# A change to a kernel

A Trainium2 kernel in raw Bass. Each change is traced through the code before it is run; then its result is given, and at the end why.

## The inputs

From the reference program:

~~~python
D_MODEL = 1024
BATCH = 1
SEQ = 512
DEPTH = 2
GRID_W = 64
D_MIX = D_MODEL
ATTN_WIDTH = D_MIX // 2
SSD_WIDTH = D_MIX - ATTN_WIDTH
HEAD_DIM = 64
N_Q_HEADS = ATTN_WIDTH // HEAD_DIM
N_KV_HEADS = 2
KV_WIDTH = N_KV_HEADS * HEAD_DIM
Q_BLOCK = 128
ROPE_THETA = 10000.0
ROPE_AXIS_DIM = HEAD_DIM // 2
SSD_HEAD_DIM = 64
SSD_HEADS = SSD_WIDTH // SSD_HEAD_DIM
SSD_GROUPS = 2
D_STATE = 128
D_CONV = 5
CONV_PAD = D_CONV // 2
CHUNK = 128
CONV_CH = SSD_WIDTH + 2 * SSD_GROUPS * D_STATE
DT_MIN = 0.001
DT_MAX = 0.1
D_IN_PROJ = ATTN_WIDTH + 2 * KV_WIDTH + SSD_WIDTH + CONV_CH + 2 * SSD_HEADS
D_FF = -(-8 * D_MODEL // (3 * 256)) * 256
EPS = 1e-6
DEPTH_2 = 1
HG_HEADS = 8
HG_HEAD_DIM = 128
HG_WIDTH = HG_HEADS * HG_HEAD_DIM
HG_CHUNK = 64
LRU_WIDTH = D_MODEL
LRU_HEADS = 8
LRU_HEAD_DIM = LRU_WIDTH // LRU_HEADS
LRU_CONV = 4
LRU_C = 8.0
CONV_WIDTH = D_MODEL
CONV_KERNEL = 31
N_BRANCH = 3
D_FF_2 = 2816
_first_inputs = second_inputs
_narrow_inputs = second_inputs
def setup_inputs(seed=0):
    out = dict(first_inputs(seed))
    for name, value in second_inputs(seed + 1).items():
        if name != "x":
            out[name + "_2"] = value
    return out
def setup_inputs(seed=0):
    import zlib
    import numpy as np
    out = dict(_drawn_inputs(seed))
    spreads = {}
    factors = {'q_norm_w': 8.0,
     'k_norm_w': 8.0,
     'cv_dw_b_2': 3.15,
     'cv_ln_g_2': 5.155,
     'cv_ln_b_2': 5.108}
    for name, (base, spread) in spreads.items():
        noise = np.random.default_rng([zlib.crc32(name.encode()), seed]).standard_normal(out[name].shape)
        drawn = base * np.exp(spread * noise) if base else spread * noise
        out[name] = __import__('jax').numpy.asarray(drawn.astype(out[name].dtype))
    for name, factor in factors.items():
        out[name] = (out[name] * factor).astype(out[name].dtype)
    return out
~~~

## The kernel

This version passes the check below. Parts that the changes do not touch are left out, as marked.

~~~python
import numpy as np
import concourse.bass as bass
from concourse import mybir
F32 = mybir.dt.float32
F32R = mybir.dt.float32r
U8 = mybir.dt.uint8
ALU = mybir.AluOpType
ACT = mybir.ActivationFunctionType
AX = mybir.AxisListType.X
P = 128
T = 512
D = 1024
DT = 8
FT = 22
NH = 8
CH = 4
RAW = 4
SPL = 4
LOOK = 3
SLOT = 1024
PARTS = (range(0, 11), range(11, 22))
PART = 11
DOWN = (((0, 6), (6, 5)), ((11, 6), (17, 5)))
SEVEN = range(4, FT, 2)
PRODUCTS = ((0, 0, True), (1, 0, True), (2, 0, True), (0, 1, False), (0, 0, False), (1, 0, False), (2, 0, False))
HALVES = (slice(0, T // 2), slice(T // 2, T))
LEVELS = (1, 2, 4, 8, 16, 32, 64)
LAST = len(LEVELS) + 2
TAPS = 31
MIX_PART = {"hf": 1024, "hq": 0, "hg": 3072, "ca": 6144, "cb": 7168}
MIX_ORDER = [(what, j + i) for j in range(0, 6, 2) for group in (("hf",), ("hq",), ("hg",), ("ca", "cb")) for i in range(2) for what in group]
MIX_ORDER += [(what, j) for group in (("hf", "hq", "hg"), ("ca", "cb")) for j in (6, 7) for what in group]
IN_ORDER = (4, 0, 10, 11, 12, 13, 14, 15, 1, 2, 3, 16, 17)
TOKEN_COLUMNS = np.concatenate([np.arange(768, 1280), np.arange(640, 768), np.arange(2304, 2320)])
WIDE = 400
RESCALED = ({(5, 3): 0, (6, 0): 2, (7, 1): 4, (7, 3): 6}, {(3, 2): 0, (5, 1): 2, (6, 0): 4, (7, 3): 6})
SPLIT_SUMS = (5, 7)
TINY = 2.0 ** -63
NORM_FFN = (1, 3, 5, 7)
ADD_FFN = (1, 3, 4, 6)
ADD_SCALE = (1.0, 1.0, 1.0, 1.0, 0.5, 1.0, 0.5)
AFTER_FFN = {2: 0, 5: 1, 6: 2, 8: 3}
AFTER_NORM = {1: 2, 3: 5, 5: 6, 7: 8}
TOKEN_NORM = (0, 2, 6)
GROUP = {
    **dict.fromkeys(["xT", "bT", "zT", "pT"], "turn"),
    **dict.fromkeys(["add", "hadd", "padd"], "add"),
    **dict.fromkeys(["uhi", "snap"], "uhi"),
    **dict.fromkeys(["gs", "dd", "ww", "cc"], "gs"),
    **dict.fromkeys(["scale", "ss", "sd", "tsum"], "scale"),
    **dict.fromkeys(["xscale", "hscale"], "xscale"),
    **dict.fromkeys(["sum", "hsum", "rmm", "romm", "cmm", "mean"], "ones"),
    **dict.fromkeys(["acc", "slo"], "acc"),
    **dict.fromkeys(["shi", "sq", "hsq", "rsq", "rosq", "csq", "sv"], "square"),
    **dict.fromkeys(["root", "hroot", "rroot", "roroot", "croot"], "rooted"),
    **dict.fromkeys(["hlo", "flo", "ylo", "yls", "sslo", "tlo"], "xlow"),
    **dict.fromkeys(["hhi", "fhi", "yhi", "yhs", "sshi", "thi"], "xhigh"),
}
def plan():
    s = []
    def fm(name, i, c0, rows=((0, DT),)):
        for r0, nr in rows:
            s.append((name, i, r0, nr, c0, P))
    def tm(name, i, c0):
        for r0 in range(0, DT, 2):
            s.append((name, i, r0, 2, c0, 512))
# ... lines 67 to 79 left out
    def ffn(a, b):
        for part, down in zip(PARTS, DOWN):
            for j in part:
                fm(a, 0, j * P)
                fm(a, 0, 2816 + j * P)
            for j in range(DT):
                fm(b, 0, j * P, down)
# ... lines 87 to 99 left out
    def branch(x):
        for j in range(8):
            fm(m, 0, 8192 + x * D + j * P)
            fm("w_branch_2", x, j * P)
# ... lines 104 to 126 left out
SIGNALS = (
# ... lines 128 to 137 left out
TIMES = {
# ... lines 139 to 157 left out
    "yhs": (("act", 1.0438),), "mu": (("act", 2.44),), "csq": (("act", 0.124),), "croot": (("act", 1.7419),),
    "cvsilu": (("act", 0.71467),), "low": (("dve", 1.23),), "ulo": (("dve", 0.80699),), "scale": (("dve", 1.192),),
    "hlo": (("dve", 0.39186),), "acc": (("dve", 0.38239),), "gs": (("dve", 1.005),), "mul": (("dve", 0.64242),),
    "flo": (("dve", 0.21674),), "add": (("dve", 2.5532),), "xscale": (("dve", 0.48202),), "conv": (("dve", 3.2),),
# ... lines 162 to 165 left out
    "gyb": (("dve", 2.0358),), "zout": (("dve", 0.35826),), "yz": (("act", 0.58785), ("dve", 0.93762),),
    "max": (("dve", 0.7),), "nrm": (("dve", 0.2),), "prs": (("act", 0.86353),), "yv": (("act", 0.37204), ("dve", 0.46663),),
    "hv": (("dve", 0.39296),), "cu": (("dve", 0.71489),), "rf": (("dve", 0.72479),), "tots": (("dve", 1.8794),),
    "up": (("dve", 0.46316),), "pick": (("dve", 0.38827),), "spread": (("act", 0.61122),), "half": (("act", 1.2432),),
# ... lines 170 to 173 left out
    "cc": (("dve", 0.95),), "sv": (("act", 1.4),), "ss": (("dve", 1.8),), "sd": (("dve", 1.25), ("act", 1.4)), "sshi": (("act", 1.03),),
    "sslo": (("dve", 1.23),), "tsum": (("dve", 3.0),), "thi": (("act", 1.03),), "tlo": (("dve", 1.23),), "padd": (("dve", 2.5532),), "hadd": (("dve", 0.48237),), "hsq": (("act", 0.63007),), "hsum": (("pe", 0.51453),),
    "hroot": (("act", 1.5269),), "hscale": (("dve", 0.75962),), "yls": (("dve", 0.24215),), "cen": (("dve", 1.2194),),
    "cscale": (("dve", 0.59131),),
}
DELAY = {"v": 0.38043, "zsilu": 0.77358, "pace1": 0.37491, "pace2": 6.0781, "turned": 0.81963, "sums": 0.30369, "ss": 1.401,
         "hsum": 0.075925, "picked": 0.55886, "lru": 5.6906, "sq": 0.27228, "third": 0.17664, "merged": 0.20081, "until": 0.087442}
MAIN_BANKS = (4, 6, 7)
HANDOVER = 0.17528
LOG_EXP = "natural_log_exp_and_others"
FUNCTIONS = {
# ... lines 185 to 189 left out
AHEAD = 1.409
PR_OF = [i % 3 if i < 8 else (3, 4, 2, 0, 1)[(i - 8) % 5] for i in range(4 * NH)]
PR_BEFORE = {i: max(k for k in range(i) if PR_OF[k] == PR_OF[i]) for i in range(4 * NH) if PR_OF[i] in PR_OF[:i]}
TOKEN_BLOCKS = (((0, 0), (1, 0), (2, 0), (3, 0)), ((0, 1), (0, 2), (0, 3), (1, 1)),
                ((1, 2), (1, 3), (2, 1), (3, 1)), ((2, 2), (3, 2), (2, 3), (3, 3)))
class Order:
    def __init__(self):
# ... lines 197 to 201 left out
        self.bank, self.after = {}, {}
# ... lines 203 to 205 left out
        self.used = 0
        self.slot_of, self.final, self.low, self.rhs, self.token = {}, {}, {}, {}, {}
        self.first, self.pair_of, self.product_end, self.products = {}, {}, {}, 0
        self.tokens = 0
        self.x = {}
        self.x_now = [("xload", j) for j in range(DT)]
        self.chains, self.filler, self.pace = [], [], 0.1
    def add(self, *step):
        group = GROUP.get(step[0], step[0])
        self.count[group] = self.n[step] = self.count.get(group, 0) + 1
        self.steps.append(step)
        t = self.now
        if FUNCTIONS.get(step[0], self.functions) != self.functions:
            self.functions = FUNCTIONS[step[0]]
            self.engine_end["act"] += 1.28
        for engine, us in TIMES.get(step[0], ()):
            t = self.engine_end[engine] = max(t, self.engine_end[engine]) + us
            if engine == "pe":
                self.now = t
            t += HANDOVER
        self.end[step] = t
        return step
    def take(self, key, ring="main"):
        self.run(lambda: any(b not in self.held for b in self.ring[ring]))
        b = min((b for b in self.ring[ring] if b not in self.held), key=lambda b: self.bank_end[b])
        self.held.add(b)
        self.bank[key], self.after[key] = b, self.emptied[b]
    def free(self, key, *evictions):
        b = self.bank[key]
        self.held.discard(b)
        self.emptied[b] = list(evictions)
        self.bank_end[b] = max(self.end[step] for _, step in evictions)
    def load(self):
        if self.next_load < len(self.slots):
            self.add("load", self.next_load)
            self.next_load += 1
    def advance(self, look=LOOK):
        while self.next_split < min(self.next_slot + look, self.used + SPL, len(self.slots)):
            k = self.next_split
            self.next_split += 1
            self.spawn(self.split(k, self.add("high", k)))
    def split(self, k, high):
        yield from self.until(high)
        self.low[k] = self.add("low", k)
        self.load()
    def slot(self, name, i, r0, c0):
        k = self.next_slot
        self.next_slot += 1
        s = self.slots[k]
        assert s[:3] + (s[4],) == (name, i, r0, c0), (s, name, i, r0, c0)
        self.advance()
        self.run(lambda: k in self.low)
        return k
    def release(self):
        self.used += 1
        self.advance()
    def spawn(self, chain):
        self.chains.append([self.now, chain])
    def resume(self, chain):
        got = next(chain[1], "end")
        if got == "end":
            self.chains = [c for c in self.chains if c is not chain]
        else:
            chain[0] = self.end[got] if isinstance(got, tuple) else self.now + got
    def beat(self):
        while any(c[0] <= self.now for c in self.chains):
            self.resume(min(self.chains, key=lambda c: c[0]))
            self.fill(self.now)
        self.fill(self.now)
    def fill(self, time):
        while self.filler and self.engine_end["dve"] <= time + AHEAD:
            got = next(self.filler[0], "end")
            if got == "end":
                self.filler.pop(0)
            elif got == "later":
                return
    def drain(self):
        while self.filler:
            got = next(self.filler[0], "end")
            if got == "end":
                self.filler.pop(0)
            elif got == "later":
                self.now += 0.5
    def run(self, ready=None):
        while self.chains and not (ready and ready()):
            chain = min(self.chains, key=lambda c: c[0])
            if chain[0] > self.now:
                self.fill(chain[0])
                self.now = max(self.now, chain[0])
            self.resume(chain)
    def until(self, *steps):
        while any(self.end.get(s, self.now + 1) > self.now for s in steps):
            yield 0.1
    def added(self, *steps):
        while any(s not in self.n for s in steps):
            yield 0.1
    def room(self, count=1, ring="side"):
        while sum(b not in self.held and self.bank_end[b] <= self.now for b in self.ring[ring]) < count:
            yield 0.1
    def product(self, p, rhs, name, i, c0, rows=((0, DT),)):
# ... lines 306 to 331 left out
    def product_tokens(self, p, rhs, name, i, c0, rescaled=None):
# ... lines 333 to 335 left out
        for r0 in range(0, DT, 2):
            k = self.slot(name, i, r0, c0)
            self.slot_of[p, r0] = k
            for c in range(CH):
                self.add("trow", p, r0, c)
                self.chunk(p, c)
                self.beat()
                if rescaled and (r0 // 2, c) in rescaled:
                    self.rescale(rhs[1], p, rescaled[r0 // 2, c])
        self.final[p] = k
    def chunk(self, p, c):
        if c == CH - 1:
            self.release()
        else:
            self.tokens += 1
            self.token[p, c] = self.tokens
    def tokens_taken(self, l):
        z, dt = ("z", l), self.add("dt", l)
        yield DELAY["v"]
        v = self.add("v", l)
        for c in (2, 3, 0, 1):
            yield DELAY["zsilu"]
            self.free((*z, c), ("act_zsilu", self.add("zsilu", l, c)))
            if c % 2:
                self.free((*z, "rest", c // 2), ("act_zsilu", ("zsilu", l, c)), ("act_v", v), ("act_dt", dt))
    def product_wide(self, p, rhs, name, i, c0, rescaled):
# ... lines 362 to 366 left out
        for r in range(DT):
            k = self.slot(name, i, r, c0)
            self.slot_of[p, r] = k
            early = r == 0 and p[1] == 0
            for c in range(CH if early else 0):
                self.add("zhigh", p, r, c)
# ... lines 373 to 379 left out
    def rescale(self, m, p, r0):
        self.run(lambda: ("root", m) in self.n)
        for j in (r0, r0 + 1):
            self.x["scale", m, j] = self.x_now[j]
            self.add("scale", m, j)
        for j in (r0, r0 + 1):
            self.after["hhi", m, j] = (p, j if (p, j) in self.slot_of else r0)
            self.add("hhi", m, j)
        for j in (r0, r0 + 1):
            self.add("hlo", m, j)
    def new_x(self, m, j):
        x = self.x_now[j]
        if m != 8:
            self.x["uhi", m, j] = self.x["ulo", m, j] = x
            self.add("uhi", m, j)
        self.x["sq", m, j] = x
        self.add("sq", m, j)
        if m != 8:
            self.add("ulo", m, j)
        if j > 0 and (m, j) != (8, DT - 1):
            self.add("acc", m, j)
    def sum_ahead(self):
        yield ("acc", 8, DT - 2)
        yield from self.room(2)
        self.take(("sum", 8, 0), "side")
        self.take(("sum", 8, 1), "side")
        self.add("sumx", 8)
# ... lines 407 to 422 left out
    def spill(self, i):
        self.x["spill", i] = list(self.x_now)
        self.add("spill", i)
    def restore(self, i):
        for j in range(DT):
            self.x_now[j] = self.add("back", i, j)
    def add_to_x(self, a, m, j):
        self.x["add", a, j] = self.x_now[j]
        self.x_now[j] = self.add("add", a, j)
        self.free(("out", a, j), ("dve_add", self.x_now[j]))
        self.new_x(m, j)
        if m == 8 and j == DT - 2:
            self.spawn(self.sum_ahead())
    def ffn(self, f, gate, up, down, i, up0):
        m = NORM_FFN[f]
        for pair in SEVEN:
            at_ = self.slots.index((gate, i, 0, DT, pair * P, P))
            self.pair_of[at_] = self.pair_of[at_ + 1] = (f, pair)
        self.x["sv", f] = list(self.x_now)
        self.advance(SPL)
        self.spawn(self.mean_square(m))
        self.product_group(("U", m), [(("gate", f, 0), gate, i, 0), (("up", f, 0), up, i, up0)])
# ... lines 445 to 447 left out
        for part, rows in zip(PARTS, DOWN):
            for j in part:
                if j + 1 in SEVEN:
                    self.spawn(self.weight_sums(f, j + 1))
                if j in SEVEN:
                    self.seven(f, gate, up, i, up0, j)
                else:
                    self.eight(f, gate, up, i, up0, j)
                self.add("fhi", f, j)
                self.add("flo", f, j)
                if m == 5 and 5 <= j < 5 + DT // 2:
                    self.run(lambda: ("sd", f) in self.n)
                    for t in (2 * j - 10, 2 * j - 9):
# ... lines 461 to 464 left out
            for j in range(DT):
                if part is not PARTS[-1]:
                    self.product(("part", f, j), ("F", f), down, i, j * P, rows)
                    self.x["padd", f, j] = self.x_now[j]
# ... lines 469 to 475 left out
    def eight(self, f, gate, up, i, up0, j):
        m = NORM_FFN[f]
        if j > 0:
            self.product(("gate", f, j), ("U", m), gate, i, j * P)
        self.free(("gate", f, j), ("dve_gs", self.add("gs", f, j)))
        self.add("silu", f, j)
        if j > 0:
            self.product(("up", f, j), ("U", m), up, i, up0 + j * P)
        self.free(("up", f, j), ("dve_mul", self.add("mul", f, j)))
    def seven(self, f, gate, up, i, up0, j):
        keys = ("seven", f, j, 0), ("seven", f, j, 1), ("seven", f, j, 2)
        for key in keys:
            self.take(key)
        slots = self.slot(gate, i, 0, j * P), self.slot(up, i, 0, up0 + j * P)
        self.slot_of["seven", f, j] = slots
        self.run(lambda: ("tlo", f, j, 1) in self.n)
        for u in range(7):
            for r in range(4):
                self.add("srow", f, j, u, r)
                if r == 3:
                    if u in (4, 6):
                        self.release()
                    else:
                        self.products += 1
                        self.product_end[f, j, u] = self.products
                self.beat()
            if u == 0 or u == 2:
                self.add("snap", f, j, u // 2)
            elif u == 1:
                self.add("dd", f, j)
            elif u == 5:
                self.add("ww", f, j)
                self.free(keys[0], ("dve_gs", self.add("gs", f, j)))
                self.add("silu", f, j)
        self.free(keys[1], ("dve_gs", ("gs", f, j)))
        self.free(keys[2], ("dve_gs", self.add("cc", f, j)))
        self.add("mul", f, j)
    def combined(self, f):
        yield self.add("sv", f)
        for k in range(4):
            if k < 3:
                done = self.add("ss", f, k)
            else:
                done = self.add("sd", f)
            yield done
            yield self.add("sshi", f, k)
            self.add("sslo", f, k)
    def weight_sums(self, f, j):
        yield from self.added(("sslo", f, 3))
        yield self.add("tsum", f, j)
        for k in range(2):
            self.add("thi", f, j, k)
        for k in range(2):
            yield ("thi", f, j, k)
            self.add("tlo", f, j, k)
    def last_tile(self, f, down, i, j):
        p = ("out", ADD_FFN[f], j)
        self.rhs[p] = ("F", f)
        self.take((*p, 0))
        self.take((*p, 1))
        for r0, nr in DOWN[-1]:
            k = self.slot(down, i, r0, j * P)
            for r in range(nr):
                self.slot_of[p, r0 + r] = (k, r, nr)
                self.add("hrow", p, r0 + r, 0)
                self.beat()
        self.final[p] = k
        self.spawn(self.last_half(0))
        for r in PARTS[-1]:
            _, i, nr = self.slot_of[p, r]
            self.add("hrow", p, r, 1)
            if i == nr - 1:
                self.release()
            self.beat()
        self.spawn(self.last_half(1))
    def last_half(self, h):
        self.add("hadd", h)
        yield self.add("hsq", h)
        yield from self.added(("sumx", 8))
        if h == 0:
            yield 1.6
        yield self.add("hsum", h)
        self.add("hroot", h)
        for j in range(DT):
            self.add("hscale", h, j)
            if j % 2:
                self.add("hstore", h, j - 1)
    def rotated(self, l, t):
        self.spawn(self.turned(l, t))
        if t > 0:
# ... lines 566 to 581 left out
    def turned(self, l, t):
        if t > 1:
            yield from self.added(("rope", l, t - 2))
        yield self.add("swap", l, t)
        yield DELAY["turned"]
        if t > 0:
            yield from self.added(("rope", l, t - 1))
        self.add("rcs", l, t)
    def head_chunk(self, l, i):
        if i >= 3:
            yield from self.added(("max", l, i - 1))
        yield self.add("max", l, i)
        if i >= 1:
            yield from self.added(("exp", l, i - 1))
# ... lines 596 to 628 left out
    def attention(self, l):
        yield from self.until(("v", l))
        for u in range(NH // 2 * CH):
            yield from self.until(("kdup", l), ("qlo", l, 1 + u // 4))
            if u >= 1:
                yield from self.added(("qk", l, u - 1))
            if u >= 2:
                yield from self.until(("exp", l, 2 * u - 3))
            while self.tokens_wait:
                yield 0.1
            self.spawn(self.pair_chunk(l, u))
            yield self.pace
    def conv(self, l, j):
        if j > 0:
            yield from self.added(("conv0", l, j - 1))
        yield self.add("conv0", l, j)
        if j > 0:
            yield from self.added(("conv", l, j - 1))
        done = self.add("conv", l, j)
        self.free(("xbc", l, j), ("dve_conv", done))
        if j % 2:
            yield done
            self.add("xsilu", l, j - 1)
            self.add("xsilu", l, j)
    def to_tokens(self, l):
# ... lines 654 to 657 left out
        for i in range(2):
            self.take(("xT", l, i), "side")
            last = self.add("xT", l, i)
        yield last
        self.free(("xT", l, 0), ("dve_xtd", self.add("xtd", l, 0)))
        self.free(("xT", l, 1), ("act_xta", self.add("xta", l, 1)))
# ... lines 664 to 723 left out
    def ssd_scores(self, l):
        yield from self.until(("xsilu", l, 7))
        for c in range(CH):
            if c > 0:
                yield from self.added(("w", l, c - 1, 1, 1))
            yield from self.room()
            self.take(("sc", l, c), "side")
            yield self.add("sc", l, c)
            self.free(("sc", l, c), ("dve_mask", self.add("mask", l, c)))
    def ssd_rows(self, l):
        for c in range(CH):
# ... lines 735 to 740 left out
            xc = self.add("xc", l, c)
            offs = [d for d in range(2) if (d, c) not in ((0, 0), (1, 3))]
            yield from self.until(*(("stadd", l, c - 1 if d == 0 else 2 - c, d) for d in offs))
            yield from self.room(len(offs) + 1)
# ... lines 745 to 783 left out
    def block1(self, l):
        self.add("tables", l)
        self.spill(l)
        self.advance(SPL)
        if l == 1:
            self.add("w45")
# ... lines 790 to 795 left out
        def raw(t, c0):
            self.product(("raw", l, t), ("H", 2 * l), "w_in", l, c0)
            taken(t)
        def taken(t):
            if t == 6:
                self.run(lambda: ("qlo", l, 0) in self.n)
            self.free(("raw", l, t), ("act_raw", self.add("raw", l, t)))
        self.ring.update(main=MAIN_BANKS, side=tuple(b for b in range(8) if b not in MAIN_BANKS))
        for chain in (self.to_tokens, self.ssd_states, self.attention):
            self.spawn(chain(l))
# ... lines 806 to 817 left out
        for chain in (self.ssd_decay, self.ssd_scores, self.ssd_rows):
            self.spawn(chain(l))
        self.run(lambda: ("yv", l, NH // 2 * CH - 1) in self.n and ("yb", l, CH - 1) in self.n)
        self.advance(SPL)
        self.product_group(("mixed", l), [(("out", 2 * l, j), "w_out", l, j * P) for j in range(CH)],
                           {DT - 4 + i: ("yz", l, i) for i in range(4)})
# ... lines 824 to 830 left out
        self.ffn(l, "w_gate", "w_up", "w_down", l, 0)
    def recurrences(self, *pair):
        for i in pair:
            yield from self.until(("fk", i))
            yield self.add("rf", i)
            self.add("tots", i)
        yield from self.until(*(("qsilu", i) for i in pair))
        for k in range(len(LEVELS) + 1):
            if k > 0:
                for i in pair:
                    up = self.add("up", i, k)
                yield up
            yield from self.room(len(pair))
            for i in pair:
                self.take(("lp", i, k), "side")
            for i in pair:
                last = self.add("lp", i, k)
                self.spawn(self.picked(i, k))
            yield last
        for i in pair:
            self.spawn(self.crossed(i))
    def crossed(self, j):
# ... lines 853 to 903 left out
    def all_taps(self):
        for j in range(0, 8, 2):
            while any(self.end.get(("cu", i), self.now + 1) > self.now for i in (j, j + 1)):
                yield "later"
            self.add("cv0", j)
            cv0 = self.add("cv0", j + 1)
            while self.end[cv0] > self.now:
                yield "later"
            for s in range(1, TAPS):
# ... lines 913 to 918 left out
    def conv_gate(self, j):
        if j >= 2:
            yield from self.added(("cu", j - 2))
        cbsig = self.add("cbsig", j)
        self.free(("cb", j), ("act_cbsig", cbsig))
        yield cbsig
        self.add("cu", j)
    def lru_in(self, j):
        self.spawn(self.gate_weights(j))
        self.product(("lx", j), ("H", 6), "w_in_mix_2", 0, 4096 + j * P)
        if j >= 2:
            self.run(lambda: ("xbt", j - 2) in self.n)
        self.free(("lx", j), ("act_lx", self.add("lx", j)))
        self.spawn(self.lru(j))
        self.product(("lg", j), ("H", 6), "w_in_mix_2", 0, 5120 + j * P)
        self.spawn(self.lru_gate(j))
    def lru_gate(self, j):
        if j >= 2:
            yield from self.added(("yl", j - 2))
        yield 0.0
        self.free(("lg", j), ("act_gelu", self.add("gelu", j)))
    def gate_weights(self, j):
        yield from self.added(("up", 6, LAST) if j < 2 else ("gates", j - 2))
        self.add("gwload", j)
# ... lines 943 to 996 left out
    def squared(self, j):
        yield DELAY["sq"] * j
        if j >= 1:
            yield from self.added(("cen", j - 1))
        if j >= 3:
            yield from self.added(("cacc", j - 2))
        yield self.add("cen", j)
        yield self.add("csq", j)
        if j > 0:
            if j > 1:
                yield from self.added(("cacc", j - 1))
            self.add("cacc", j)
    def third(self, j):
        yield DELAY["third"] * j
        yield self.add("cscale", j)
        if j > 0:
            yield from self.added(("cvsilu", j - 1))
        yield self.add("cvsilu", j)
        yield from self.added(("merge", 1, 7))
        if j > 0:
            yield from self.added(("yls", 2, j - 1))
        yield self.add("yhs", 2, j)
        self.add("yls", 2, j)
    def branch(self, x, j):
        self.product(("bg", x, j), ("H", 6), "w_in_mix_2", 0, 8192 + x * D + j * P)
        self.free(("bg", x, j), ("act_bsig", self.add("bsig", x, j)))
        if x == 0 and j == 0:
            self.run(lambda: ("ylo", 7) in self.n)
        self.product(("br", x, j), ("split", x) if x else ("heads",), "w_branch_2", x, j * P)
        self.spawn(self.merged(x, j))
    def merged(self, x, j):
        yield DELAY["merged"]
        if j > 0:
            yield from self.added(("merge", x, j - 1))
        self.free(("br", x, j), ("dve_merge", self.add("merge", x, j)))
    def block2(self):
# ... lines 1033 to 1037 left out
        self.add("masks")
        self.advance(SPL)
        self.spawn(self.mean_square(6))
        self.ring.update(main=(0, 1, 2, 3, 4, 5), side=(6, 7))
# ... lines 1042 to 1048 left out
        def first_gate(j):
            if j >= 2:
                yield from self.added(("far", j - 2))
            yield 0.0
            self.free(("hf", j), ("act_fk", self.add("fk", j)))
            if j >= 6:
                self.spawn(self.recurrences(j))
            elif j % 2:
                self.spawn(self.recurrences(j - 1, j))
        def queries(j):
            yield from self.added(("fk", j))
            self.free(("hq", j), ("act_qsilu", self.add("qsilu", j)))
        def last_gate(j):
            if j >= 2:
                yield from self.added(("ry", j - 2))
            yield 0.0
            self.free(("hg", j), ("act_gsilu", self.add("gsilu", j)))
        def conv_value(j):
            yield 0.0
            self.free(("ca", j), ("act_ca", self.add("ca", j)))
# ... lines 1069 to 1102 left out
    def whole(self):
# ... lines 1104 to 1109 left out
        for j in range(DT):
# ... lines 1111 to 1114 left out
            if j < SPL + 2:
                self.low[j] = self.add("low", j)
            if j > 0:
                self.add("sq", 0, j - 1)
# ... lines 1119 to 1131 left out
def build(nc, xkeep, stream, xin, vecs, consts, masks, limits, rope, hbias, gates, out):
# ... lines 1133 to 1136 left out
    K = 1024
    def sb(name, kib, shape, dt=F32):
        return nc.alloc_sbuf_tensor_at(name, [P] + shape, dt, offset=base + int(kib * K))
    def two_by_two(name, kib):
        flat = sb(name, kib, [4 * T + P])
        x = flat[:, 0:4 * T].rearrange("p (a w b) -> p w a b", a=2, w=2)
        return flat, x[:, 0], x[:, 1]
    X = sb("X", 0, [DT, T])
    WR = sb("WR", 16, [RAW, SLOT])
    WHI = sb("WHI", 32, [SPL, SLOT], F32R)
    WLO = sb("WLO", 48, [SPL, SLOT], F32R)
    CON = sb("CON", 64, [7, P])
    VEC = sb("VEC", 67.5, [nvec])
    MSK = sb("MSK", 71, [len(LEVELS), 64], U8)
    MSF = sb("MSF", 164, [len(LEVELS), 64])
    NEGB = sb("NEGB", 72, [8])
    OML = sb("OML", 72.0625, [8])
    LBV = sb("LBV", 72.125, [8])
    C8 = sb("C8", 72.1875, [8])
    SMT = sb("SMT", 72.25, [4, 8])
    QNS = sb("QNS", 72.5, [2])
    RSC = sb("RSC", 72.5625, [CH])
    W45 = sb("W45", 72.625, [DT])
    ACC = sb("ACC", 204, [T])
    SQF, SQ, HF = two_by_two("SQF", 74)
    SQH = sb("SQH", 74, [T], F32R)
    SQL = sb("SQL", 76, [T], F32R)
    CONR = (None, sb("ONR", 71.4375, [P], F32R))
    RS = sb("RS", 82, [T])
    HHI = sb("HHI", 84, [DT, T], F32R)
    HLO = sb("HLO", 100, [DT, T], F32R)
    YHI = sb("YHI", 116, [DT, T], F32R)
    YLO = sb("YLO", 132, [DT, T], F32R)
    FHI = sb("FHI", 116, [PART, T], F32R)
    FLO = sb("FLO", 138, [PART, T], F32R)
    SHI = sb("SHI", 160, [4, 4, 256], F32R)
    SLO = sb("SLO", 176, [4, 4, 256], F32R)
    THI = sb("THI", 192, [4, T], F32R)
    TLO = sb("TLO", 206, [4, T], F32R)
    WT = sb("WT", 200, [2, T]), sb("WT2", 214, [2, T])
    SV = sb("SV", 192, [4, 256])
    SUMS = sb("SUM1", 196, [4, 256]), sb("SUM2", 206, [4, 256]), sb("SUM4", 210, [4, 256]), sb("SUM3", 200, [4, 256])
    P1, Q5 = WT[0][:, 0, 0:256], WT[0][:, 0, 256:T]
    DD, WW = WT[0][:, 1, 0:256], WT[0][:, 1, 256:T]
    UP2 = WT[1][:, 0, :]
    RQ = sb("RQ", 0, [4, T])
    ROT = sb("ROT", 148, [2, T])
    COS = sb("COS", 152, [T])
    SIN = sb("SIN", 154, [T])
    Z = sb("Z", 156, [CH, T])
    XBC = sb("XBC", 164, [DT, T])
    QS = (sb("QS", 180, [4, T], F32R), sb("QS2", 207.5, [4, T], F32R))
    KDS = (sb("KDH", 188, [2, T], F32R), sb("KDL", 215.5, [2, T], F32R))
    V = sb("V", 192, [CH, P])
    PR = sb("PR", 194, [2, T])
    PT = sb("PT", 198, [2, 2, CH, P])
    NM = sb("NM", 206, [8])
    RSM = sb("RSM", 206.0625, [8])
    RIN = sb("RIN", 206.125, [8])
    DTR = sb("DTR", 206.25, [CH, 16])
    SGB = sb("SGB", 74, [4, T])
    RRS = sb("RRS", 82, [T])
    XST = XBC
    BT = sb("BT", 8, [CH, 256])
    XCD = sb("XCD", 12, [T])
    XCE = sb("XCE", 14, [T])
    MF = sb("MF", 206.5, [2, P])
    MB = sb("MB", 72.75, [2, P])
    STF = sb("STF", 124, [3, T])
    SD = sb("SD", 130, [7, CH, 16])
    STB = sb("STB", 140, [3, T])
    EX = sb("EX", 146, [5, CH, 16])
    DTE = sb("DTE", 147.25, [CH, 16])
    SS = sb("SS", 147.5, [2, 8])
    RUNA = sb("RUNA", 84, [4, T])
    RUNB = sb("RUNB", 148, [4, T])
    LIM = sb("LIM", 82, [4, P])
    DE = sb("DE", 92, [2, 4, 4, P])
    XCF = sb("XCF", 108, [T])
    XCB = sb("XCB", 110, [T])
    YAS = (sb("YA", 112, [T]), sb("YA2", 14, [T]))
    YTS = (sb("YT", 10, [T]), sb("YT2", 12, [T]))
    YBS = (sb("YB", 114, [T]), sb("YB2", 8, [T]))
    FB = sb("FB", 0, [2, T])
    QKF = sb("QKF", 4, [5 * T])
    QB, KB = (QKF[:, i * T:(i + 2) * T].rearrange("p (a b) -> p a b", a=2) for i in (0, 2))
    GB = sb("GB", 12, [2, T])
    YL = sb("YL", 0, [DT, T])
    GHA = sb("GHA", 156, [4, T])
    GHB = sb("GHB", 196, [4, T])
    MLO = sb("MLO", 148, [DT, T], F32R)
    MHI = sb("MHI", 164, [DT, T], F32R)
    CVA = sb("CVA", 148, [2, T])
    WARM = sb("WARM", 116, [T])
    SGA = sb("SGA", 152, [2, T])
    SAC = sb("SAC", 156, [2, CH, P])
    SAD = sb("SAD", 78, [2, CH, 64])
    TT = sb("TT", 160, [2, T])
    HB = sb("HB", 132, [D])
    CU = sb("CU", 164, [DT, T])
    VH = sb("VH", 180, [CH, D])
    MG = sb("MG", 180, [DT, T])
    SOF = sb("SOF", 204, [768])
    LX = sb("LX", 196, [2, T])
    GG = sb("GG", 200, [2, T])
    XBS = (sb("XB", 74, [T]), sb("XB2", 158, [T]))
    ROL = sb("ROL", 80, [T], F32R)
    GR = sb("GR", 76, [T])
    GI = sb("GI", 78, [T])
    GA = sb("GA", 80, [T])
    GT = sb("GT", 82, [T])
    GM = sb("GM", 156, [T])
    GW = sb("GW", 160, [2, 256])
    LMU = sb("LMU", 204, [T])
    PS = [nc.alloc_psum_tensor(f"PS{i}", [P, 512], F32) for i in range(8)]
    IDN, ONES, BONES, TRIF, TRIB, UP, LOW = (CON[:, i, :] for i in range(7))
    def vec(name, i=0, n=1):
        return VEC[:, at[name] + i:at[name] + i + n]
    S = {name: nc.alloc_semaphore(name) for name in SIGNALS}
    s_head, s_con, s_rope, s_hb, s_out, s_spill, s_lim, s_keys = (nc.alloc_semaphore(x) for x in ("s_head", "s_con", "s_rope", "s_hb", "s_out", "s_spill", "s_lim", "s_keys"))
    s_turn = [nc.alloc_semaphore(f"s_turn{i}") for i in range(2)]
    s_x = [nc.alloc_semaphore(f"s_x{i}") for i in range(DT)]
    s_back = [nc.alloc_semaphore(f"s_back{i}") for i in range(DT)]
    s_gw = [nc.alloc_semaphore(f"s_gw{i}") for i in range(2)]
    s_w = [nc.alloc_semaphore(f"s_w{i}") for i in range(RAW)]
    PRS = (PR[:, 0, :], PR[:, 1, :], SGB[:, 1, :], RQ[:, 3, :], RQ[:, 0, :])
    NORM_COLUMN = (at["nmix", 0], at["nffn", 0], at["nmix", 1], at["nffn", 1], at["fnorm"], at["nf1"], at["nmix2"], at["nf2"], at["nfin"])
# ... lines 1264 to 1266 left out
    def norm_weight(m, j):
        if m == 5:
            return W45[:, j:j + 1]
        return VEC[:, NORM_COLUMN[m] + j:NORM_COLUMN[m] + j + 1]
    def rooted(q, m):
        if m == 5:
            q.wait_ge(S["dve_root5"], 2)
        else:
            q.wait_ge(S["act_rooted"], n["root", m])
    def col(l, name, i=0, count=1):
        return VEC[:, at[name, l] + i:at[name, l] + i + count]
    def slot_tiles(k):
        part = slice(0, o.slots[k][3] * o.slots[k][5])
        return WR[:, k % RAW, part], WHI[:, k % SPL, part], WLO[:, k % SPL, part]
    def weights(k):
        size = o.slots[k][3] * o.slots[k][5]
        hi, lo = WHI[:, k % SPL, 0:size], WLO[:, k % SPL, 0:size]
        return (x.rearrange("p (r c) -> p r c", r=o.slots[k][3]) for x in (hi, lo))
    def combination(f, k):
        return SUMS[k][:, :, :].rearrange("p r t -> p (r t)")
    def block_weights(f, j, u):
        k_gate, k_up = o.slot_of["seven", f, j]
        if u in (0, 4):
            hi, lo = weights(k_gate)
            return hi[:, u:u + 4, :], lo[:, u:u + 4, :]
        if u == 6:
            hi, lo = weights(k_up)
            return hi[:, 4:8, :], lo[:, 4:8, :]
        i = {1: 1, 2: 0, 3: 3, 5: 2}[u]
        return (x[:, i, :].rearrange("p (r c) -> p r c", r=4) for x in (THI, TLO))
    def block_tokens(u, r):
        if u in (0, 4):
            return HHI[:, u + r, HALVES[0]], HLO[:, u + r, HALVES[0]]
        if u == 3:
            return HHI[:, 4 + r, HALVES[1]], HLO[:, 4 + r, HALVES[1]]
        i = {1: 1, 2: 0, 5: 3, 6: 2}[u]
        return SHI[:, i, r, :], SLO[:, i, r, :]
    def totals(j, h):
        if h == 1:
            return FB[:, j % 2, :]
        return TT[:, j % 2, T - 2 * T // h:T - T // h]
    def first_and_last(j, h):
        at_ = j % 2 * T + h
        x = QKF[:, at_:at_ + 2 * (2 * T - h)].rearrange("p (w x) -> p w x", w=2)[:, :, 0:T]
        return x.rearrange("p w (n z) -> p n w z", z=2 * h)[:, :, :, 0:h]
    def query(h):
        return QS[h // 4][:, h % 4, :]
    def halves(l, t):
        src = RQ[:, (2 + t) % 4, :]
        for i, half in enumerate((slice(0, 64), slice(64, P))):
            if t == 0:
                yield src[half, :], KDS[0][half, i, :], KDS[1][half, i, :]
            else:
                both = query(2 * t - 2 + i)
                yield src[half, :], both[half, :], both[64 - 64 * i:P - 64 * i, :]
    def heads_by(x, count=8, width=64):
        return x.unsqueeze(2).to_broadcast([P, count, width])
    def by_head(x):
        return x.rearrange("p (h d) -> p h d", h=8)
    def third_gate(j):
        return (GHA if j < 4 else GHB)[:, j % 4, :]
    class Waits:
        def __init__(self, engine):
            self.engine, self.passed = engine, {}
        def wait_ge(self, sem, value):
            if self.passed.get(id(sem), 0) < value:
                self.passed[id(sem)] = value
                self.engine.wait_ge(sem, value)
    def weights_split(q, k):
        q.wait_ge(S["dve_low"], n[o.low[k]])
    def emptied(q, key):
        for signal, step in o.after[key]:
            q.wait_ge(S[signal], n[step])
    def done(q, p):
        q.wait_ge(S["pe_slot"], o.final[p] + 1)
    def done_chunk(q, p, c):
        if c == CH - 1:
            q.wait_ge(S["pe_slot"], o.final[p] + 1)
        else:
            q.wait_ge(S["pe_token"], o.token[p, c])
    def x_ready(q, made):
        kind, i, *j = made if made[0] != "xload" else (made[0], 0, made[1])
        if kind == "padd":
            q.wait_ge(S["dve_add"], n[made])
        elif kind == "xload":
            q.wait_ge(s_x[j[0]], 16)
        elif kind == "back":
            q.wait_ge(s_back[j[0]], 16 * (i + 1))
        elif kind == "add":
            q.wait_ge(S["dve_add"], n[made])
        else:
            q.wait_ge(S["dve_xscale"], n[made])
    def tensor_engine(e):
        q = Waits(e)
        def transposes(key, sources, ident=IDN):
            out = PS[o.bank[key]]
            emptied(q, key)
            for i, src in enumerate(sources):
                t = e.transpose(out[:, i * P:(i + 1) * P], src, ident)
            return t
# ... lines 1367 to 1737 left out
    def scalar_engine(e):
        q = Waits(e)
        own = [0]
        def settle(instruction):
            own[0] += 1
            instruction.then_inc(S["act_own"], 1)
            q.wait_ge(S["act_own"], own[0])
        def inverse_root(dst, src, count, eps, signal):
            settle(e.activation(dst, src, ACT.Ln, bias=eps, scale=1.0 / count))
            e.activation(dst, dst, ACT.Exp, scale=-0.5).then_inc(S[signal], 1)
# ... lines 1748 to 1750 left out
        for step in o.steps:
# ... lines 1752 to 1756 left out
            if kind == "high":
                k, = a
                raw, hi, lo = slot_tiles(k)
                q.wait_ge(s_w[k % RAW], 16 * (k // RAW + 1))
                if k >= SPL:
                    q.wait_ge(S["pe_slot"], k - SPL + 1)
# ... lines 1763 to 1782 left out
            elif kind == "thi":
                f, j, k = a
                q.wait_ge(S["dve_scale"], n["tsum", f, j])
                if j - 2 in SEVEN:
                    q.wait_ge(S["pe_slot"], o.slot_of["seven", f, j - 2][1] + 1)
# ... lines 1788 to 1800 left out
            elif kind == "sq":
                m, j = a
                x_ready(q, o.x[step])
                if m in AFTER_FFN:
                    q.wait_ge(S["dve_mul"], n["mul", AFTER_FFN[m], FT - 1])
                if m == 6:
                    q.wait_ge(S["dve_xscale"], n["xscale", 4, DT - 1])
# ... lines 1808 to 1847 left out
            elif kind == "hroot":
                h, = a
                q.wait_ge(S["pe_ones"], n["hsum", h])
                q.wait_ge(S["dve_xlow"], n["flo", 3, FT - 1])
                inverse_root(HF[:, 1, HALVES[h]], PS[o.bank["sum", 8, h]][:, HALVES[h]], D, vec("eps"), "act_rooted")
            elif kind == "hhi":
# ... lines 1854 to 1917 left out
            elif kind == "qhi":
# ... lines 1919 to 1922 left out
                for src, high, low in halves(l, t):
                    last = e.copy(high, src)
                last.then_inc(S["act_qhigh"], 1)
            elif kind == "xta":
                l, b = a
# ... lines 1928 to 1979 left out
            elif kind == "exp":
                l, i = a
                k = i % 8
                q.wait_ge(S["dve_max"], n["max", l, i])
                if i in PR_BEFORE:
                    q.wait_ge(S["pe_turn"], n["pT", l, PR_BEFORE[i]])
# ... lines 1986 to 2184 left out
    def vector_engine(e):
# ... lines 2186 to 2188 left out
        def settle(instruction):
            own[0] += 1
            instruction.then_inc(S["dve_own"], 1)
            q.wait_ge(S["dve_own"], own[0])
        q.wait_ge(s_head, 16)
        for step in o.steps:
# ... lines 2195 to 2227 left out
            elif kind == "tsum":
# ... lines 2229 to 2231 left out
                for k in (k_gate, k_up):
                    q.wait_ge(s_w[k % RAW], 16 * (k // RAW + 1))
                if j - 2 in SEVEN:
                    q.wait_ge(S["dve_mul"], n["mul", f, j - 2])
# ... lines 2236 to 2436 left out
            elif kind == "qlo":
                l, t = a
                q.wait_ge(S["act_qhigh"], n["qhi", l, t])
                for src, high, low in halves(l, t):
                    last = e.tensor_tensor(low, src, high.bitcast(F32), ALU.subtract)
                last.then_inc(S["dve_qlow"], 1)
            elif kind == "xtd":
                l, b = a
                q.wait_ge(S["pe_turn"], n["xT", l, 1])
                e.tensor_copy(XST[:, 0, :], PS[o.bank["xT", l, b]][:, :]).then_inc(S["dve_xtd"], 1)
            elif kind == "dta":
# ... lines 2448 to 2450 left out
                settle(e.tensor_scalar(sd[0], x0, -1.0, None, ALU.mult))
                e.tensor_tensor(sd[0], sd[0], x0, ALU.max).then_inc(S["dve_chain"], 1)
                q.wait_ge(S["act_chain"], 3 * l + 1)
                e.tensor_scalar(sd[2], sd[1], 1.0, None, ALU.add).then_inc(S["dve_chain"], 1)
# ... lines 2455 to 2528 left out
            elif kind == "goff":
                l, c, d = a
                YA, YB = YAS[c % 2], YBS[c % 2]
# ... lines 2532 to 2537 left out
            elif kind == "gyb":
                l, c = a
                YA = YAS[c % 2]
# ... lines 2541 to 2544 left out
            elif kind == "zout":
                l, c = a
                YA = YAS[c % 2]
# ... lines 2548 to 2557 left out
            elif kind == "max":
# ... lines 2559 to 2561 left out
                if i >= 8:
                    q.wait_ge(S["act_exp"], n["exp", l, i - 8])
                e.tensor_reduce(NM[:, k:k + 1], PS[o.bank["qk", l, i]][:, :], AX, ALU.max, negate=True).then_inc(S["dve_max"], 1)
            elif kind == "nrm":
                l, u = a
# ... lines 2567 to 2575 left out
            elif kind == "small":
# ... lines 2577 to 2585 left out
                settle(e.tensor_scalar(s[0], lam, -1.0, None, ALU.mult))
                e.tensor_tensor(s[1], s[0], lam, ALU.max).then_inc(S["dve_chain"], 1)
                q.wait_ge(S["act_chain"], 8)
                e.tensor_scalar(s[2], s[1], 1.0, None, ALU.add).then_inc(S["dve_chain"], 1)
# ... lines 2590 to 2676 left out
            elif kind == "xbt":
                j, = a
                q.wait_ge(S["act_xb0"], n["xb0", j])
                XB = XBS[j % 2]
# ... lines 2681 to 2747 left out
    def gpsimd_engine(e):
        q = Waits(e)
        for step in o.steps:
# ... lines 2751 to 2767 left out
            elif kind == "ya":
                l, c = a
                YA = YAS[c % 2]
# ... lines 2771 to 2785 left out
    def sync_engine(e):
        q = Waits(e)
        e.dma_start(VEC[:, 0:DT], vecs[:, 0:DT]).then_inc(s_head, 16)
        for step in o.steps:
# ... lines 2790 to 2796 left out
            elif kind == "load":
                k, = a
                if k >= RAW:
                    q.wait_ge(S["dve_low"], n[o.low[k - RAW]])
                    if k - RAW in o.pair_of:
                        q.wait_ge(S["dve_scale"], n[("tsum", *o.pair_of[k - RAW])])
                size = o.slots[k][3] * o.slots[k][5]
                src = stream[offset[k]:offset[k] + P * size].rearrange("(p n) -> p n", p=P)
                e.dma_start(WR[:, k % RAW, 0:size], src).then_inc(s_w[k % RAW], 16)
            elif kind == "tables":
                l, = a
# ... lines 2808 to 2847 left out
PAIRED = np.concatenate([np.arange(16) + k for k in (0, 32, 16, 48)])
# ... lines 2849 to 2871 left out
def kernel(**inputs):
# ... lines 2873 to 2888 left out
    def put(key, v):
        v = v.reshape(-1, P).T
        vecs[:, at[key]:at[key] + v.shape[1]] = v
    def rows(key, v):
        v = v.reshape(1, -1)
        vecs[:, at[key]:at[key] + v.shape[1]] = np.broadcast_to(v, (P, v.shape[1]))
# ... lines 2895 to 2921 left out
    for name, v in (("stream", stream), ("xin", xin), ("vecs", vecs), ("consts", consts), ("masks", masks), ("limits", limits),
                    ("rope", rope), ("hbias", hbias), ("gates", gates)):
        arrays[f"in_{name}"] = v
        args.append(nc.dram_tensor(f"in_{name}", v.shape, _mybir.dt.from_np(v.dtype), kind="ExternalInput").ap())
    out = nc.dram_tensor("out_0", (P, DT * T), _mybir.dt.float32, kind="ExternalOutput").ap()
    xkeep = nc.dram_tensor("xkeep", (P, DT * T), _mybir.dt.float32, kind="Internal").ap()
# ... lines 2928 to 2932 left out
~~~

## The check

Each version is built for the chip and then run in the instruction-level simulator with its race detector on. The run must end, and the outputs must be finite and agree with the reference within bounds. A version can fail by a data race, a semaphore race, a deadlock, NaN or inf, wrong values, a read of memory that it has not written, or a refusal by the build. The simulator fills memory that was never written with NaN and refuses most reads of bytes that still belong to an earlier tile.

## Change 1, to the kernel above

~~~diff
--- before.py
+++ after.py
@@ -21,7 +21,7 @@
 PARTS = (range(0, 11), range(11, 22))
 PART = 11
 DOWN = (((0, 6), (6, 5)), ((11, 6), (17, 5)))
-SEVEN = range(4, FT, 2)
+SEVEN = range(5, FT, 2)
 PRODUCTS = ((0, 0, True), (1, 0, True), (2, 0, True), (0, 1, False), (0, 0, False), (1, 0, False), (2, 0, False))
 HALVES = (slice(0, T // 2), slice(T // 2, T))
 LEVELS = (1, 2, 4, 8, 16, 32, 64)
@@ -242,8 +242,12 @@
     def advance(self, look=LOOK):
         while self.next_split < min(self.next_slot + look, self.used + SPL, len(self.slots)):
             k = self.next_split
+            if k - RAW in self.pair_of and not self.summed(self.pair_of[k - RAW]):
+                break
             self.next_split += 1
             self.spawn(self.split(k, self.add("high", k)))
+    def summed(self, pair):
+        return ("tsum", *pair) in self.n
     def split(self, k, high):
         yield from self.until(high)
         self.low[k] = self.add("low", k)
@@ -522,7 +526,11 @@
             self.add("sslo", f, k)
     def weight_sums(self, f, j):
         yield from self.added(("sslo", f, 3))
+        last = max(k for k, pair in self.pair_of.items() if pair == (f, j))
+        while last - RAW not in self.low:
+            yield 0.1
         yield self.add("tsum", f, j)
+        self.advance()
         for k in range(2):
             self.add("thi", f, j, k)
         for k in range(2):
~~~

### Trace

1. The hunks, in order.
   - `SEVEN` goes from 4,6,…,20 to 5,7,…,21, nine tiles either way. It touches `THI`, `TLO`, `WT`, `WT2`, `SHI`, `SLO`, `pair_of` and three main PSUM banks per tile.
   - `advance` breaks if the slot four back is an unsummed pair slot; `summed` looks in `self.n`.
   - `weight_sums` delays `tsum` until `last - RAW` is in `self.low`, then calls `advance()`.

2. Indices. Each pair value is below 22, so `self.slots.index((gate, i, 0, DT, pair * P, P))` reaches 21*128 = 2688, below 2816. `fm(a, 0, j * P)` is followed by `fm(a, 0, 2816 + j * P)`, so gate is g and up is g+1, as `at_ + 1` says. Tile 0 stays with `product_group`. `j in SEVEN` and `j - 2 in SEVEN` follow the new parity. `eight` takes 4, 6, …, 20, and the first seven tile is 5.

3. First trip, j=4. `weight_sums(f, 5)` is spawned and waits for `("sslo", f, 3)`. Is `last` right? The two keys with value (f,5) are g and g+1, so `last` = g+1 and low(g-3) is needed. `next_slot` is g-2 at this point, so slot g-3 has already passed `self.run(lambda: k in self.low)`. The new loop exits at once. `tsum` 5 has no predecessor because 3 is not in `SEVEN`. `WT` (200–204 KiB) covers SUM3, and `tsum` 5 waits in its `else` branch on `dve_xlow` for `("sslo", f, 3)`.

4. Trip at the part boundary, j=10. Tile 11 is now a pair, and `DOWN` puts 8*2 = 16 slots between up 10 and gate 11. Would an early `tsum` block the Vector queue? It waits on `s_w` for g+1, whose load waits low(g-3), also a Vector step. Emitted at j=10 it would stand before that low, a cycle. The new loop holds it until low(g-3) is emitted. Then loads through g+1 depend only on lows already earlier in Vector order, and high(g-3) needs `pe_slot` g-6, released by `self.used + SPL`. No cycle remains.

5. Can slot g+4 be split before `tsum`? Load g+4 waits `tsum`, so low(g+4) ahead of it would deadlock. The splitting bound requires `used` > g. Slot g is released at u=4 of `seven`, after `self.run(lambda: ("tlo", f, j, 1) in self.n)`. So `tsum` is already present; the guard is a second lock. The break cannot strand `slot` either: `weight_sums` is spawned one tile earlier and calls `advance()` itself.

6. Does the added `advance()` emit something too early? It keeps `self.used + SPL`, so high(k) waits `pe_slot` k-3 only for releases already emitted. It appends to `self.chains` inside `resume`, which uses `next` and does not iterate over the list at that moment.

7. Raw slots and semaphores. `s_w[k % RAW]` could pass `16 * (k // RAW + 1)` only through load k+4. That load waits both low(k) and `n[("tsum", *o.pair_of[k - RAW])]`, so the values stay distinct.

8. Reuse at tile 11. `tsum` 11 overwrites `WT` after `q.wait_ge(S["dve_mul"], n["mul", f, 9])`. `thi` 11 overwrites `THI` after `slot_of["seven", f, 9][1] + 1`. `tlo` comes after `thi`. The 16 part-0 down slots read `FHI`/`FLO` (116–160 KiB), not 192–218. The waits in `fhi` for refilling F at tile 11 are not printed.

9. Middle and last trips: 13 repeats 5 with its predecessor 11, gate g and up g+1 following up 12 directly. Tile 21 is now the last reader of `SHI`, `SLO`, `THI` and `TLO`. Do later owners wait for it? The down products follow it on TensorE, and the Trainium skill states that matmuls complete in program order. Each `add` waits for those products, and `x_ready` waits for the `add`. Also, `sq` after an FFN waits `mul` at FT-1 = 21, which `seven` emits last. For f=3, `hroot` waits `flo` 3,21.

10. Banks. `seven` takes three banks through `take`, which runs chains until one is unheld. It frees one with `gs` after u=5, the second also with `gs`, and the third with `cc`. At tile 11 part outputs may still hold banks; their frees and the ring are in left-out lines of `ffn`. A `self.run()` without a condition between tile 10 and the first of the 16 down slots would spin on the new loop, but none is printed.

11. f=2 (m=5), j=5..8: `run` waits for `sd`, which `combined` emits without needing any seven tile. The added work at t=0..7 is unseen. No operand shape changes: tiles are still 8 by 128 weights and halves of 256 tokens.

12. Weighing. No printed line yields a cycle, race or misread. The riskiest access is `tsum` 11 reading `WR` across the part boundary, closed by `while last - RAW not in self.low`. Residual risk is in unseen lines tied to even tiles or the F refill. The forecast is that it passes.

Verdict before the run: it passes the check (chance of passing: 77 in 100).

### Result

The version passed the check. It also gave the right result on a Trainium2 chip.

## Why change 1 passed

A near version deadlocked:

~~~text
DeadlockException: Deadlock detected!
simulate(): machine quiescent with 36 timeline(s) still parked — deadlock:
  core 0 I-17661: parked on SemWait { wait: SyncWait { sync_type: semaphore, id: 255, ant_name: Some("s_w3"), wait_mode: sem_ge_imm, wait_value: Some(272), wait_reg: None }, receive_overhead_ns: 11 }
  core 0 I-23388: parked on SemWait { wait: SyncWait { sync_type: semaphore, id: 156, ant_name: Some("dve_gs"), wait_mode: sem_ge_imm, wait_value: Some(20), wait_reg: None }, receive_overhead_ns: 8 }
[cut]
~~~

From that version to this one:

~~~diff
--- before.py
+++ after.py
@@ -527,4 +527,7 @@
     def weight_sums(self, f, j):
         yield from self.added(("sslo", f, 3))
+        last = max(k for k, pair in self.pair_of.items() if pair == (f, j))
+        while last - RAW not in self.low:
+            yield 0.1
         yield self.add("tsum", f, j)
         self.advance()
~~~

Starting `SEVEN` at 5 makes tile 11 a seven-product tile, and it is the first tile of the second part. Its weight sums are spawned at j=10, while 16 down slots (`DOWN[0]` has two row groups for each of eight outputs) still stand before its gate slot g. The step `tsum` waits on `s_w` for both g and g+1. The load of g+1 waits for `n[o.low[k - RAW]]`, the Vector step `low` of g-3. If `tsum` is emitted first, the in-order Vector queue waits for a load that needs a later Vector step.

The loop `while last - RAW not in self.low` prevents this order. The even `SEVEN` was protected because neither part began with a pair tile.

The near version lacks only that loop. Its wait for `s_w3` at 272 is 16*17, so slot 67, likely one of tile 11's pair. Its wait for `dve_gs` at 20 fits tile 10. Tiles 0 to 4 give 5, tile 5 gives 9, tile 6 gives 10, tile 7 gives 14, tile 8 gives 15, tile 9 gives 19 and tile 10 gives 20. Vector is likely parked in `tsum` 11 ahead of `gs` 10. The rule comes from the code's waits and the Trainium skill's FIFO queue for VectorE. The message shows the stall, but names neither instruction's engine.

The trace in hindsight. Step 4 decided it: it found the part boundary, the 16 down slots and the cycle that the new loop breaks, and the near version's deadlock bears it out.



Step 5 argues that the guard in `advance` is a second lock; no version with the odd `SEVEN` was run without it. Step 8 rested on unprinted waits for refilling F. Step 9 took the waits of `add` from left-out code. Step 10 left the banks held at tile 11 and the calls between the parts open, and step 11 the added work for f=2. The pass settles these for the simulated order, and the separate chip run gave the right result.

To carry over. When a change moves which tiles need a weight sum ahead of time, find the tile that follows other slots in the stream, and check that the Vector `low` which frees each awaited raw slot is emitted before the waiting `tsum`.
